# A change to a kernel

A Trainium2 kernel in Tile. Each change is traced through the code before it is run; then its result is given, and at the end why.

## The inputs

From the reference program:

~~~python
D_MODEL = 1024
BATCH = 1
SEQ = 256
DEPTH = 2
N_MIXERS = 2
BLOCK_Q = 128
DA_HEADS = 8
DA_HEAD_DIM = 64
SB_HEADS = 16
SB_HEAD_DIM = 64
REL_BUCKETS = 32
REL_MAX_DIST = 128
MOE_GROUPS = 4
MOE_EXPERTS_PER_GROUP = 8
MOE_TOP_K = 2
MOE_HIDDEN = 512
N_EXPERTS = MOE_GROUPS * MOE_EXPERTS_PER_GROUP
DEEPNORM_ALPHA = (2 * DEPTH) ** 0.25
DEEPNORM_BETA = (8 * DEPTH) ** -0.25
LN_EPS = 1e-5
RMS_EPS = 1e-6
NEG_INF = -1e30
N_DA_LAYERS = (DEPTH + 1) // 2
N_SB_LAYERS = DEPTH // 2
kernel_name = "hybrid_diffattn_stickbreak_hmoe_deepnorm"
~~~

The reference program's inputs, by name, type and shape:

~~~text
x: float32 [1, 256, 1024]
rel_table: float32 [32, 8]
da_wq: float32 [1, 1024, 1024]
da_wk: float32 [1, 1024, 1024]
da_wv: float32 [1, 1024, 1024]
da_wo: float32 [1, 1024, 1024]
da_lq1: float32 [1, 64]
da_lk1: float32 [1, 64]
da_lq2: float32 [1, 64]
da_lk2: float32 [1, 64]
da_subln_g: float32 [1, 128]
sb_wq: float32 [1, 1024, 1024]
sb_wk: float32 [1, 1024, 1024]
sb_wv: float32 [1, 1024, 1024]
sb_wo: float32 [1, 1024, 1024]
ln_mix_g: float32 [2, 1024]
ln_mix_b: float32 [2, 1024]
ln_ffn_g: float32 [2, 1024]
ln_ffn_b: float32 [2, 1024]
moe_w_group: float32 [2, 1024, 4]
moe_b_group: float32 [2, 4]
moe_w_expert: float32 [2, 1024, 32]
moe_b_expert: float32 [2, 32]
moe_w1: float32 [2, 32, 1024, 512]
moe_w3: float32 [2, 32, 1024, 512]
moe_w2: float32 [2, 32, 512, 1024]
~~~

## The kernel

This version passes the check below. Parts that the changes do not touch are left out, as marked.

~~~python
import math
from contextlib import ExitStack
import concourse.bass as bass
import concourse.tile as tile
from concourse import mybir
from concourse._compat import with_exitstack
F32 = mybir.dt.float32
F32R = mybir.dt.float32r
BF = mybir.dt.bfloat16
I32 = mybir.dt.int32
AF = mybir.ActivationFunctionType
OP = mybir.AluOpType
AX = mybir.AxisListType
ET = mybir.EngineType
P = 128
D = 1024
S = 256
NT = S // P
KC = D // P
DEPTH = 2
N_EXP = 32
N_GRP = 4
EPG = 8
HID = 512
BUCKETS = 32
MAX_DIST = 128
ALPHA = (2 * DEPTH) ** 0.25
LAM_INIT = 0.8 - 0.6 * math.exp(0.0)
NEG = -1e30
CAP = 64
GRP = 256 // CAP
VEC = 384
RING = 16
SPLIT = 5
LAST_SPLIT = 27
STAY = ((4, 8, 2, 4), (6, 8, 2, 4))
LATE_SPLIT = 56
PROJ_BANKS = ('ASASAAA', 'ASAAAAA')
WARM_START, WARM_ROUTE, WARM_NORM = 8, 4, 20
@with_exitstack
def trunk(ctx: ExitStack, tc: tile.TileContext, a, out, dbg=None):
    nc = tc.nc
    ctx.enter_context(tc.manual_schedule())
    cp = ctx.enter_context(tc.tile_pool(name="cp", bufs=1))
    pS = ctx.enter_context(tc.tile_pool(name="pS", bufs=2, space=bass.MemoryType.PSUM))
    pA = ctx.enter_context(tc.tile_pool(name="pA", bufs=2, space=bass.MemoryType.PSUM))
    pY = ctx.enter_context(tc.tile_pool(name="pY", bufs=2, space=bass.MemoryType.PSUM))
    dr = ctx.enter_context(tc.tile_pool(name="dr", bufs=1, space=bass.MemoryType.DRAM))
    rg = ctx.enter_context(tc.tile_pool(name="rg", bufs=RING))
    sp = ctx.enter_context(tc.tile_pool(name="sp", bufs=1))
    sm = ctx.enter_context(tc.tile_pool(name="sm", bufs=2))
    wp = ctx.enter_context(tc.tile_pool(name="wp", bufs=1))
    def bankS():
        return pS.tile([P, 2, 512], F32, name="bS")
    def bankA():
        return pA.tile([P, 512], F32, name="bA")
    def bankY():
        return pY.tile([P, 512], F32, name="bY")
    class X:
        @classmethod
        def new(cls):
            cls.x = wp.tile([P, 2048], F32, name="x").rearrange("p (t d) -> p t d", t=NT)
    def blk(i, g, dt=F32):
        return wp.tile([P, 1024], dt, name=f"T{i}").rearrange("p (g n) -> p g n", g=g)
    def load_ring(src, g, w, parts=1):
        t = rg.tile([P, 2048], F32, name="w").rearrange("p (g w) -> p g w", g=g)
        for i in range(0, g, g // parts):
            nc.sync.dma_start(t[:, i:i + g // parts], src[:, i:i + g // parts])
        return lambda i, lo, hi: t[:, i, lo:hi]
    def load_blocks(ids):
        def load(src, g, w):
            n = g // 2
            t = [blk(i, n) for i in ids]
            for i in range(2):
                nc.sync.dma_start(t[i], src[:, i * n:(i + 1) * n])
            return lambda i, lo, hi: t[i // n][:, i % n, lo:hi]
        return load
    def load_rows(src, g, w):
        t = wp.tile([P, 2048], F32, name="x").rearrange("p (g w) -> p g w", g=g)
        nc.sync.dma_start(t, src)
        return lambda i, lo, hi: t[:, i, lo:hi]
    def load_split(tag):
        def load(src, g, w):
            n = w // 512
            t = [sp.tile([P, 512], F32, name=tag, bufs=SPLIT) for _ in range(4)]
            for i in range(4):
                nc.sync.dma_start(t[i], src[:, i // n, (i % n) * 512:(i % n + 1) * 512])
            return lambda i, lo, hi: t[i * n + lo // 512][:, lo % 512:(hi - 1) % 512 + 1]
        return load
# ... lines 90 to 93 left out
    LATE = {(0, 0): "T12", (0, 2): "T38", (0, 3): "T67", (0, 4): "wl", (0, 5): "x", (1, 0): "wh"}
    for layer in range(DEPTH):
        pre = "da" if layer == 0 else "sb"
        def add_cols(nm, h, i):
            v = a[pre + nm][0].rearrange("(k p) n -> p k n", p=P)
            queue.append((("at", layer, nm, h, i), (v[:, 4 * i:4 * i + 4, h * 512:(h + 1) * 512], 4, 512)))
# ... lines 100 to 120 left out
    def fits(place, key):
        return place == "ring" or key[0] == "moe" and (place == "T12" or key[2] < LAST_SPLIT)
    def refill(names=("ring",), parts=1):
        free.extend(names)
        while free and state["n"] < len(queue):
            place = free.pop(0)
            key, item = queue[state["n"]]
            if fits(place, key):
                n = 2 if state["n"] + 1 == len(queue) else parts
                loaded[key] = places[place](*item, *((n,) if place == "ring" else ()))
                used[key] = place
                state["n"] += 1
    def load_late(layer, *names):
        for at, place in LATE.items():
            if place in names:
                loaded["moe", layer, *at] = places[place](*late_items[layer][at])
                used["moe", layer, *at] = place
    def take_at():
        state["taken"] += 1
        return loaded.pop(at_keys[state["taken"] - 1])
    def take_moe(layer, e):
        return [loaded.pop(("moe", layer, e, j)) for j in range(6)]
    def freed(layer, e):
        return [used[("moe", layer, e, j)] for j in range(6)]
    tab = cp.tile([BUCKETS, 8], F32, name="tab")
    pool0 = ExitStack()
    ph0 = pool0.enter_context(tc.tile_pool(name="at0", bufs=1))
    oneh = ph0.tile([P, VEC], F32, name="aT", bufs=2)[0:BUCKETS]
# ... lines 149 to 156 left out
    zerob = cp.tile([P, P], BF, name="zerob")
    nc.vector.memset(zerob, 0.0)
    def zero(ps):
        nc.tensor.matmul(ps, zerob, zerob[:, None, :].to_broadcast([P, 4, P]), start=True, stop=False,
                         skip_group_check=True)
    def warm(n):
        if n:
            ps = bankA()
            for _ in range(n):
                zero(ps)
    warm(WARM_START)
    oneb = cp.tile([P, P], BF, name="oneb")
    nc.vector.memset(oneb, 1.0)
    jp = ph0.tile([P, VEC], F32, name="at", bufs=2)[:, 0:P]
    nc.gpsimd.iota(jp, pattern=[[1, P]], base=0, channel_multiplier=-1, allow_small_or_imprecise_dtypes=True)
    ident = cp.tile([P, P], F32, name="ident")
    nc.vector.tensor_scalar(ident, jp, 0.0, None, op0=OP.is_equal)
    identb = cp.tile([P, P], BF, name="identb")
    nc.vector.tensor_scalar(identb, jp, 0.0, None, op0=OP.is_equal)
    upb = cp.tile([P, P], BF, name="upb")
    nc.vector.tensor_scalar(upb, jp, 0.0, None, op0=OP.is_gt)
    tri = cp.tile([P, P], F32R, name="tri")
    nc.vector.tensor_scalar(tri, jp, 0.0, -1.0, op0=OP.is_le, op1=OP.mult)
    ones = cp.tile([P, P], F32R, name="ones")
    nc.vector.tensor_scalar(ones, jp, 0.0, -1.0, op0=OP.mult, op1=OP.add)
    negone = ones.bitcast(F32)
    maskb = cp.tile([P, P], BF, name="maskb")
    nc.vector.tensor_scalar(maskb, jp, 0.0, NEG, op0=OP.is_le, op1=OP.mult)
    scaled = cp.tile([P, P], F32, name="scaled")
    nc.vector.tensor_scalar(scaled, ident, ALPHA, None, op0=OP.mult)
    io = cp.tile([P, 256], F32, name="io")
    nc.gpsimd.iota(io, pattern=[[1, 256]], base=1, channel_multiplier=0, allow_small_or_imprecise_dtypes=True)
    order = cp.tile([P, N_EXP], F32, name="order")
    nc.gpsimd.iota(order, pattern=[[-1, N_EXP]], base=N_EXP, channel_multiplier=0, allow_small_or_imprecise_dtypes=True)
    mhalf = cp.tile([P, 16], F32, name="mhalf")
    nc.vector.memset(mhalf, -0.5)
    wr = cp.tile([P, KC, 36], F32, name="wr")
    rb = cp.tile([P, 36], F32, name="rb")
    gcs = [cp.tile([P, 2, KC], F32, name=f"gc{i}") for i in range(DEPTH)]
    gps = [cp.tile([P, 2, KC], F32, name=f"gp{i}") for i in range(DEPTH)]
    fold = cp.tile([P, 36], F32, name="fold")
    def row(ap, n):
        return bass.AP(tensor=ap.tensor, offset=ap.offset, ap=[[0, P], [1, n]])
    def load_layer(layer):
        nc.sync.dma_start(wr[:, :, 0:4], a["moe_w_group"][layer].rearrange("(k p) n -> p k n", p=P))
        nc.sync.dma_start(wr[:, :, 4:36], a["moe_w_expert"][layer].rearrange("(k p) n -> p k n", p=P))
        nc.sync.dma_start(rb[:, 0:4], row(a["moe_b_group"][layer], 4))
        nc.sync.dma_start(rb[:, 4:36], row(a["moe_b_expert"][layer], 32))
        for i, nm in enumerate(("ln_mix_g", "ln_mix_b")):
            nc.sync.dma_start(gcs[layer][:, i, :], a[nm][layer].rearrange("(k p) -> p k", p=P))
            nc.sync.dma_start(gps[layer][:, i, :], a[nm][layer].rearrange("(p k) -> p k", p=P))
    def fold_router(tmp, gc):
        wb = tmp[:, 0:288].rearrange("p (k n) -> p k n", k=KC)
        sums = tmp[:, 288:360]
        nc.vector.tensor_tensor(wb, wr, gc[:, 1, :, None].to_broadcast([P, KC, 36]), op=OP.mult)
        nc.vector.reduce_sum(sums[:, 36:72], wb.rearrange("p k n -> p n k"), axis=AX.X)
        nc.vector.tensor_tensor(wr, wr, gc[:, 0, :, None].to_broadcast([P, KC, 36]), op=OP.mult)
        nc.vector.reduce_sum(sums[:, 0:36], wr.rearrange("p k n -> p n k"), axis=AX.X)
        return sums
    def fold_done(sums):
        ps = bankY()
        mean = sums[:, 0:36]
        nc.tensor.matmul(ps[:, 0:72], negone, sums, start=True, stop=True)
        nc.vector.tensor_scalar(mean, ps[:, 0:36], 1.0 / D, None, op0=OP.mult)
        nc.vector.tensor_tensor(wr, wr, mean[:, None, :].to_broadcast([P, KC, 36]), op=OP.add)
        nc.vector.tensor_tensor(fold, rb, ps[:, 36:72], op=OP.subtract)
    def ln_stats(st, t, h, src):
        nc.vector.bn_stats(st[t][:, h, :], src)
    def ln_tiles():
        return [sm.tile([P, 2, 6], F32, name=f"st{t}") for t in range(NT)]
    def ln_scale(st, t):
        mv = sm.tile([P, 2], F32, name="mv")
        rs = sm.tile([P, 1], F32, name="rs")
        nc.vector.bn_aggr(mv, st[t])
        nc.vector.tensor_scalar(rs, mv[:, 1:2], 1e-5, None, op0=OP.add)
        nc.gpsimd.tensor_tensor(rs, rs, mhalf[:, 0:1], op=OP.pow)
        return mv, rs
    def turned(ap):
        return ap.rearrange("p (q k) -> p k q", k=KC)
    def chunks(ap):
        return ap.rearrange("p (k q) -> p k q", k=KC)
    def halves(t):
        return [X.x[:, t, 0:512], X.x[:, t, 512:D]]
    def transpose_x(k, put):
        for t in range(NT):
            ps = bankY()
            for kk in range(4):
                nc.tensor.transpose(ps[:, kk * P:(kk + 1) * P], X.x[:, t, (k + kk) * P:(k + kk + 1) * P], ident)
            put(t, k, ps.rearrange("p (k n) -> p k n", k=4))
    def split(dh, dl, src, hi=nc.scalar.copy, lo=nc.vector):
        hi(dh, src)
        lo.tensor_tensor(dl, src, dh.bitcast(F32), op=OP.subtract)
    def split_next(hold, engines=None):
# ... lines 250 to 256 left out
        wh = sp.tile([P, 512], F32R, name="wh", bufs=SPLIT)
        wl = sp.tile([P, 512], F32R, name="wl", bufs=SPLIT)
# ... lines 259 to 263 left out
    def new_hold(layer):
        even = (nc.vector.tensor_copy if layer else nc.scalar.copy, nc.vector)
        return {"n": 0, "ready": [], "engines": (even, (nc.vector.tensor_copy, nc.gpsimd),
                                                  (nc.scalar.copy, nc.vector), (nc.scalar.copy, nc.gpsimd))}
    def attention(layer, ph, ln_ffn):
        xh = sp.tile([P, KC, S], F32R, name="xh")
        xl = sp.tile([P, KC, S], F32R, name="xl")
        nc.scalar.preload_act_table_set("natural_log_exp_and_others")
        def put_x(t, k, ps):
            split(xh[:, k:k + 4, t * P:(t + 1) * P], xl[:, k:k + 4, t * P:(t + 1) * P], ps)
        oh, ol = {}, {}
# ... lines 275 to 278 left out
        def put_o(c, ps, scale=None):
            i = c // 4
            if c % 4 == 0:
                oh[i] = sp.tile([P, 4, S], F32R, name="xh") if i else blk(6, 4, F32R)
                ol[i] = sp.tile([P, 4, S], F32R, name="xl") if i else blk(7, 4, F32R)
            dh, dl = oh[i][:, c % 4, :], ol[i][:, c % 4, :]
            if scale is None:
                split(dh, dl, ps)
            else:
                nc.scalar.activation(dh, ps, AF.Copy, scale=scale)
                nc.vector.scalar_tensor_tensor(dl, ps, scale, dh.bitcast(F32), op0=OP.mult, op1=OP.subtract)
        def proj_T(ps, k, wh, wl):
            for cb in range(4):
                o = ps[cb // 2][:, (cb % 2) * 256:(cb % 2) * 256 + 256]
                cs = slice(cb * P, (cb + 1) * P)
                nc.tensor.matmul(o, wh[:, cs], xh[:, k, :], start=k == 0 and cb % 2 == 0, stop=False,
                                 skip_group_check=True)
                nc.tensor.matmul(o, wh[:, cs], xl[:, k, :], start=False, stop=False, skip_group_check=True)
                nc.tensor.matmul(o, wl[:, cs], xh[:, k, :], start=False, stop=k == KC - 1, skip_group_check=True)
        def proj_N(ps, sh, sl, k, c, wh, wl, ts=range(NT)):
            for t in ts:
                tok = slice(t * P, (t + 1) * P)
                nc.tensor.matmul(ps[t], sh[:, c, tok], wh, start=k == 0, stop=False)
                nc.tensor.matmul(ps[t], sh[:, c, tok], wl, start=False, stop=False)
                nc.tensor.matmul(ps[t], sl[:, c, tok], wh, start=False, stop=k == KC - 1)
        run = (diff_heads if layer == 0 else stick_heads)(ph, put_o)
# ... lines 305 to 319 left out
        def residual(t, h):
            z = halves(t)[h]
            nc.vector.scalar_tensor_tensor(z, z, ALPHA, acc[h][t], op0=OP.mult, op1=OP.add)
            ln_stats(st, t, h, z)
        def pair(kind):
            if kind == "A":
                return [bankA(), bankA()]
            b2 = bankS()
            return [b2[:, 0], b2[:, 1]]
        def middle(u):
            for f, *args in run.mid.get(u, []):
                f(*args)
# ... lines 332 to 401 left out
        def finish_wo(t, cs):
            for c in cs:
                proj_N(acc[1], oh[1], ol[1], 4 + c, c, *hold["ready"][c], ts=[t])
        def turn_z(t, i, copy):
            ps = bankS()[:, 0] if PROJ_BANKS[layer][6] == "S" else bankA()
            for kk in range(4):
                nc.tensor.transpose(ps[:, kk * P:(kk + 1) * P], X.x[:, t, (4 * i + kk) * P:(4 * i + kk + 1) * P], ident)
            copy(xT[i][:, :, t * P:(t + 1) * P], ps.rearrange("p (k n) -> p k n", k=4))
        def logits(t, i):
            for k in range(4 * i, 4 * i + 4):
                nc.tensor.matmul(lp[:, t * 36:(t + 1) * 36], xT[k // 4][:, k % 4, t * P:(t + 1) * P], wr[:, k, :],
                                 start=k == 0, stop=k == KC - 1)
# ... lines 414 to 423 left out
        yh = sp.tile([P, NT, D], F32R, name="xh")
        yl = sp.tile([P, NT, D], F32R, name="xl")
# ... lines 426 to 435 left out
        nb = sm.tile([P, 1], F32, name="nb")
# ... lines 437 to 446 left out
        def __init__(self):
            self.q, self.k, self.v = [], [], []
            self.early, self.mid, self.begin = {}, {}, None
    def diff_heads(ph, put_o):
        R = Heads()
        turns = [0]
        def wide():
            turns[0] += 1
            return blk(8, 1)[:, 0] if turns[0] % 2 else ph.tile([P, 2 * VEC], F32, name="f3")
        lq = ph.tile([P, VEC], F32, name="aT", bufs=2)[:, 0:256].rearrange("p (i n) -> p i n", i=4)
        for i, nm in enumerate(("da_lq1", "da_lk1", "da_lq2", "da_lk2")):
            nc.sync.dma_start(lq[:, i, :], row(a[nm], 64))
        sg = ph.tile([P, 1], F32, name="sg")
        nc.sync.dma_start(sg, a["da_subln_g"].rearrange("o p -> p o"))
        btr = []
        def spread():
            ps = bankY()
            nc.tensor.matmul(ps[0:8, 0:VEC], tab, oneh, start=True, stop=True)
            vec = ph.tile([P, VEC], F32, name="at", bufs=2)[0:8]
            nc.vector.tensor_copy(vec, ps[0:8, 0:VEC])
            nc.vector.memset(vec[:, 0:P - 1], NEG)
            scr = dr.tile([8, VEC], F32, name="scr")
# ... lines 469 to 477 left out
        nlam = ph.tile([P, 1], F32, name="nlam")
        def prepare():
            pr = ph.tile([P, VEC], F32, name="at", bufs=2)[:, 0:128].rearrange("p (i n) -> p i n", i=2)
            nc.vector.tensor_tensor(pr, lq[:, 0:4:2, :], lq[:, 1:4:2, :], op=OP.mult)
            ls = ph.tile([P, 2], F32, name="ls")
            nc.vector.reduce_sum(ls, pr, axis=AX.X)
            nc.scalar.activation(ls, ls, AF.Exp)
            nc.vector.tensor_tensor(nlam, ls[:, 1:2], ls[:, 0:1], op=OP.subtract)
            nc.vector.tensor_scalar(nlam, nlam, -LAM_INIT, None, op0=OP.add)
            nc.vector.tensor_scalar(sg, sg, 1.0 - LAM_INIT, None, op0=OP.mult)
        cols = (slice(0, 128), slice(128, 384))
        def bias(i):
            if i % 2 == 0:
                R.bt = blk(3, 4)
            for h in (2 * i, 2 * i + 1):
                v = btr[h // 4][:, h % 4, S - 1:S]
                v = bass.AP(tensor=v.tensor, offset=v.offset, ap=[v.ap[0], [-1, S]])
                nc.vector.tensor_tensor(R.bt[:, h % 4, :], v, v, op=OP.max)
        bcol = (slice(128, 256), slice(0, 256))
        held = {}
        def s1(h):
# ... lines 499 to 506 left out
            mx = sm.tile([P, 2, NT], F32, name="mx")
            ss = sm.tile([P, 2, NT], F32, name="ss")
# ... lines 509 to 514 left out
        def s1e(h):
            p, mx, ss = held[h]
            for c in range(2):
                for t in range(NT):
                    nc.scalar.activation(p[:, c, cols[t]], p[:, c, cols[t]], AF.Exp, bias=mx[:, c, t:t + 1],
                                         accum_out=ss[:, c, t:t + 1])
            held[h] = p, ss
        def s2(h):
            p, ss = held.pop(h)
            ri = sm.tile([P, 2, NT], F32, name="ri", bufs=6)
            cf = sm.tile([P, NT], F32, name="cf")
            nc.vector.reciprocal(ri, ss)
            nc.vector.scalar_tensor_tensor(cf, ss[:, 0, :], nlam, ri[:, 1, :], op0=OP.mult, op1=OP.mult)
            at = ph.tile([P, VEC], F32, name="at", bufs=2)
            for t in range(NT):
                nc.vector.scalar_tensor_tensor(at[:, cols[t]], p[:, 1, cols[t]], cf[:, t:t + 1], p[:, 0, cols[t]],
                                               op0=OP.mult, op1=OP.add)
            held[h] = at, ri
        def s3(h):
            at, ri = held.pop(h)
            ps = bankY()
            for b in range(3):
                nc.tensor.transpose(ps[:, b * P:(b + 1) * P], at[:, b * P:(b + 1) * P], ident)
            aT = ph.tile([P, VEC], F32, name="aT", bufs=2)
            nc.scalar.copy(aT, ps[:, 0:VEC])
            held[h] = aT, ri
        def s4(h):
            aT, ri = held.pop(h)
            v = R.v[h // 4]
            if h % 4 == 0:
                R.o = blk(2, NT)
            po = bankY()
            hs = slice((h % 4) * P, (h % 4 + 1) * P)
            nc.tensor.matmul(po[:, 0:P], aT[:, 0:P], v[:, 0, hs], start=True, stop=True)
            nc.tensor.matmul(po[:, P:2 * P], aT[:, P:2 * P], v[:, 0, hs], start=True, stop=False)
            nc.tensor.matmul(po[:, P:2 * P], aT[:, 2 * P:3 * P], v[:, 1, hs], start=False, stop=True)
            nc.vector.tensor_tensor(R.o[:, :, hs], po[:, 0:256].rearrange("p (t n) -> p t n", t=NT),
                                    ri[:, 0, :, None].to_broadcast([P, NT, P]), op=OP.mult)
        def norm(i):
            ov = R.o[:, :, (i % 2) * 256:(i % 2) * 256 + 256].rearrange("p t (h n) -> p t h n", h=2)
            sq = wide()[:, 0:512].rearrange("p (t h n) -> p t h n", t=NT, h=2)
            ms = sm.tile([P, NT, 2], F32, name="ms")
            nc.scalar.activation(sq, ov, AF.Square)
            nc.vector.reduce_sum(ms, sq, axis=AX.X)
            nc.vector.tensor_scalar(ms, ms, 1.0 / P, 1e-6, op0=OP.mult, op1=OP.add)
            nc.gpsimd.tensor_tensor(ms, ms, mhalf[:, 0:4].rearrange("p (t h) -> p t h", t=NT), op=OP.pow)
            held[-1 - i] = ov, ms
        def normed(i):
            ov, ms = held.pop(-1 - i)
            nc.vector.tensor_tensor(ov, ov, ms[:, :, :, None].to_broadcast([P, NT, 2, P]), op=OP.mult)
        def turn(h):
            ps = bankY()
            for t in range(NT):
                nc.tensor.transpose(ps[:, t * P:(t + 1) * P], R.o[:, t, (h % 4) * P:(h % 4 + 1) * P], ident)
            put_o(h, ps[:, 0:256], sg)
# ... lines 570 to 583 left out
    def stick_heads(ph, put_o):
        R = Heads()
        held = {}
# ... lines 587 to 611 left out
        def l2(c):
            zs, z, l = held[c]
            nc.vector.scalar_tensor_tensor(l, z, 0.0, l, op0=OP.max, op1=OP.add)
            lh = blk(8, 1, F32R)[:, 0, 0:2 * VEC] if c % 2 else ph.tile([P, 2 * VEC], F32R, name="lh")
            ll = ph.tile([P, 2 * VEC], F32R, name="ll", bufs=2)
            split(lh, ll, l, nc.vector.tensor_copy, nc.vector)
            held[c] = zs, z, l, lh, ll
        def l3(c):
            zs, z, l, lh, ll = held.pop(c)
            right = zs[:, 0].rearrange("p (j n) -> p j n", j=2)[:, :, P:S]
            for v in (lh, ll):
                nc.tensor.matmul(zs[:, 0], tri, v[:, 0:2 * S], start=False, stop=False, skip_group_check=True)
                nc.tensor.matmul(zs[:, 1, 0:S], tri, v[:, 2 * S:], start=False, stop=v is ll, skip_group_check=True)
                nc.tensor.matmul(right, ones, v[:, 2 * S:].rearrange("p (j n) -> p j n", j=2), start=False,
                                 stop=v is ll, skip_group_check=True)
            nc.scalar.activation(l, z, AF.Exp)
            held[c] = l
        def l4(i):
            v = R.v[i // 2]
            ps = bankY()
            for c in range(2):
                for b in range(2):
                    n = S - b * P
                    for j in range(2):
                        hc = slice(((2 * i + c) % 4) * P + j * 64, ((2 * i + c) % 4) * P + j * 64 + 64)
                        nc.tensor.matmul(ps[j * 64:(j + 1) * 64, c * S + b * P:(c + 1) * S], v[:, b, hc],
                                         held[2 * i + j][:, b * 2 * S + c * n:b * 2 * S + (c + 1) * n],
                                         start=b == 0 and c == 0, stop=b == 1, skip_group_check=True)
            for c in range(2):
                put_o(2 * i + c, ps[:, c * S:(c + 1) * S])
# ... lines 642 to 648 left out
        for i, (u1, u4) in enumerate(((8, 13), (13, 17), (19, 23), (23, 27))):
            R.plan[u1].append((2, l1, i))
            R.plan[u4].append((0, l4, i))
        R.plan = {u: [(f, c) for _, f, c in sorted(v, key=lambda i: (i[0], i[2]))] for u, v in R.plan.items()}
        return R
    def sml(n, nm, dt=F32):
        return sp.tile([P, NT, n], dt, name=nm)
    def router(layer):
        lg, le, mk = sml(36, "lg"), sml(N_EXP, "le"), sml(N_EXP, "mk", BF)
        tiles = {nm: (sml(1, nm + "m"), sml(1, nm + "n"), sml(n, nm + "h"))
                 for nm, n in (("g", N_GRP), ("a", N_EXP), ("b", N_EXP))}
        def first(src, n, nm, out_op, out_scale=None):
            m, m2, h = tiles[nm]
            for t in range(NT):
                nc.vector.scalar_tensor_tensor(h[:, t], src[:, t], m[:, t], order[:, N_EXP - n:], op0=OP.is_equal,
                                               op1=OP.mult)
            for t in range(NT):
                nc.vector.reduce_max(m2[:, t], h[:, t], axis=AX.X)
            for t in range(NT):
                if out_scale is None:
                    nc.vector.tensor_scalar(h[:, t], h[:, t], m2[:, t], None, op0=out_op)
                else:
                    nc.vector.tensor_scalar(h[:, t], h[:, t], m2[:, t], out_scale, op0=out_op, op1=OP.mult)
            return h
        def masked(src, mask, nm):
            for t in range(NT):
                out = le[:, t] if nm == "b" else le[:, t].rearrange("p (g e) -> p g e", g=N_GRP)
                nc.vector.tensor_tensor_reduce(out, src[t], mask[t], 1.0, NEG, OP.add, OP.max, tiles[nm][0][:, t])
        def route(lp, sc):
# ... lines 678 to 680 left out
            for t in range(NT):
                nc.vector.reduce_max(tiles["g"][0][:, t], lg[:, t, 0:4], axis=AX.X)
            gneg = first(lg[:, :, 0:4], N_GRP, "g", OP.not_equal, NEG)
            masked([lg[:, t, 4:36].rearrange("p (g e) -> p g e", g=N_GRP) for t in range(NT)],
                   [gneg[:, t, :, None].to_broadcast([P, N_GRP, EPG]) for t in range(NT)], "a")
            h1 = first(le, N_EXP, "a", OP.is_equal, NEG)
            masked([le[:, t] for t in range(NT)], [h1[:, t] for t in range(NT)], "b")
            h2 = first(le, N_EXP, "b", OP.is_equal)
            for t in range(NT):
                nc.vector.scalar_tensor_tensor(mk[:, t], h1[:, t], 0.0, h2[:, t], op0=OP.is_lt, op1=OP.add)
        return route, (lg, mk, tiles["g"][0], tiles["a"][0], tiles["b"][0], tiles["a"][2], tiles["b"][2])
    def moe(layer, ph, norm):
# ... lines 693 to 698 left out
        for i in range(WARM_ROUTE):
            for t in range(NT):
                for h in range(2):
                    zero(acc[t][h])
        ps = bankY()
        nc.tensor.matmul(ps[:, 0:32], upb, mk[:, 0, :], start=True, stop=True)
        nc.tensor.matmul(ps[:, 32:64], oneb, mk[:, 0, :], start=True, stop=False)
        nc.tensor.matmul(ps[:, 32:64], upb, mk[:, 1, :], start=False, stop=True)
        nc.tensor.matmul(ps[:, 64:96], oneb, mk[:, 0, :], start=True, stop=False)
        nc.tensor.matmul(ps[:, 64:96], oneb, mk[:, 1, :], start=False, stop=True)
        pos = sml(N_EXP, "pos")
        nc.vector.scalar_tensor_tensor(pos, ps[:, 0:64].rearrange("p (t e) -> p t e", t=NT), 1.0, mk,
                                       op0=OP.add, op1=OP.mult)
        counts = ps[0:1, 64:96]
        gate = sml(N_EXP, "gate")
        def finish_gates():
            ge = sml(4, "ge")
# ... lines 716 to 720 left out
            nc.scalar.preload_act_table_set("silu_and_others")
            gs = sml(1, "gs")
            nc.vector.reduce_sum(gs, ge, axis=AX.X)
            den = sml(1, "den")
            nc.vector.scalar_tensor_tensor(den, ex, 1.0, gs, op0=OP.add, op1=OP.mult)
            w1 = sml(1, "w1")
            nc.vector.reciprocal(w1, den)
            w2 = sml(1, "w2")
            nc.vector.tensor_tensor(w2, ex, w1, op=OP.mult)
            nc.vector.tensor_tensor(h1, mk, h2, op=OP.subtract)
            for t in range(NT):
                nc.vector.tensor_scalar(gate[:, t], h1[:, t], w1[:, t], None, op0=OP.mult)
            for t in range(NT):
                nc.vector.scalar_tensor_tensor(gate[:, t], h2[:, t], w2[:, t], gate[:, t], op0=OP.mult, op1=OP.add)
        def gather(g):
            oh = ph.tile([P, NT, GRP, CAP], F32R, name="oh")
            for t in range(NT):
                nc.vector.tensor_tensor(oh[:, t], io[:, None, 0:CAP].to_broadcast([P, GRP, CAP]),
                                        pos[:, t, g * GRP:(g + 1) * GRP, None].to_broadcast([P, GRP, CAP]),
                                        op=OP.is_equal)
            xg = [blk(i, 4) for i in (4, 5)]
            def step(i, bank=bankA):
                k = 2 * i
                ps = bank()
                for kk in range(2):
                    c = slice((k + kk) * P, (k + kk + 1) * P)
                    n = 0
                    for t in range(NT):
                        for part in (xh, xl):
                            nc.tensor.matmul(ps[:, kk * 256:kk * 256 + 256], part[:, t, c],
                                             oh[:, t].rearrange("p e c -> p (e c)"), start=n == 0, stop=n == 3)
                            n += 1
                for kk in range(2):
                    sv, g, b = ps[:, kk * 256:kk * 256 + 256], gc[:, 0, k + kk:k + kk + 1], gc[:, 1, k + kk:k + kk + 1]
                    if i % 2:
                        nc.scalar.activation(xg[(k + kk) // 4][:, (k + kk) % 4, :], sv, AF.Identity, scale=g, bias=b)
                    else:
                        nc.vector.tensor_scalar(xg[(k + kk) // 4][:, (k + kk) % 4, :], sv, g, b, op0=OP.mult, op1=OP.add)
            return xg, step
        def combine(gT, gs, yh, yl, last=False):
            for t in range(NT):
                for y in (yh, yl):
                    for h in range(2):
                        r = slice(h * 64, h * 64 + 64)
                        nc.tensor.matmul(acc[t][h], gT[r, t * P:(t + 1) * P], y[r, :], start=False,
                                         stop=last and y is yl, skip_group_check=True, tile_position=(h * 64, 0))
        def marks(e, b0, C, tag):
            gg = ph.tile([P, NT, P // C, C], F32, name="gg" + tag)
            for t in range(NT):
                nc.vector.tensor_scalar(gg[:, t], io[:, None, b0:b0 + C].to_broadcast([P, P // C, C]),
                                        pos[:, t, e:e + 1], None, op0=OP.is_equal)
            return gg.rearrange("p t a b -> p t (a b)")
        def gates(e, gg, gT, gs, bank):
            ps = bank()
            for t in range(NT):
                nc.tensor.transpose(ps[:, t * P:(t + 1) * P], gg[:, t], ident)
            for t in range(NT):
                nc.tensor.matmul(ps[:, S:S + 1], gg[:, t], gate[:, t, e:e + 1], start=t == 0, stop=t == NT - 1)
            nc.scalar.copy(gT, ps[:, 0:S])
            nc.scalar.copy(gs, ps[:, S:S + 1])
        def outputs(e, tag):
            n = 1 if tag else 2
            y = blk(3 if tag else 6 + e % 2, 2, F32R)
            return (ph.tile([P, S], F32R, name="gT" + tag, bufs=n), ph.tile([P, 1], F32, name="gv" + tag, bufs=n),
                    y[:, 0], y[:, 1])
        def stay(i, e):
            if e + 1 == N_EXP:
                hum(STAY[layer][i])
        def hum(n):
            for i in range(n):
                nc.tensor.matmul(acc[i % NT][i // NT % 2], zerob, zerob[:, None, :].to_broadcast([P, 4, P]),
                                 start=False, stop=False, skip_group_check=True)
        def expert(e, b0, C, xs, w1, w3, w2, tag, out, fill=None, between=None, first=None):
            gT, gs, yh, yl = out
            bank = bankY if tag else bankA
            nt = P // C
            W = 2 * HID // nt
            gg = marks(e, b0, C, tag)
            ps = bank()
            if first is not None:
                first(0)
            for k in range(KC):
                if k in (0, 4) and not tag:
                    stay(k // 4, e)
                if first is not None and k % 2 == 0:
                    first(k // 2 + 1)
                for j in range(nt):
                    w = (w1, w3)[2 * j // nt][k // 4]
                    j2 = j % (nt // 2)
                    nc.tensor.matmul(ps[j * C:(j + 1) * C, 0:W], xs(k), w(k % 4, j2 * W, (j2 + 1) * W),
                                     start=k == 0, stop=k == KC - 1, skip_group_check=True, tile_position=(0, j * C))
            if between is not None:
                between()
            U = blk(8, 1)[:, 0]
            u = U[:, 0:HID]
            ud = u[:, 0:W].rearrange("x (q c p) -> x q c p", c=2, p=P)
            us = ps[:, 0:W].rearrange("x (q p c) -> x q p c", c=2, p=P)
            nc.vector.tensor_copy(ud[:, :, 0], us[:, :, :, 0])
            nc.scalar.copy(ud[:, :, 1], us[:, :, :, 1])
            gates(e, gg, gT, gs, bank)
            ps = bank()
            for c in range(W // P):
                nc.tensor.transpose(ps[:, c * P:(c + 1) * P], u[:, c * P:(c + 1) * P], ident)
            if fill is not None:
                fill()
            if not tag:
                stay(2, e)
            pv = ps[:, 0:W].rearrange("p (c n) -> p c n", n=P)
            s, hT = (U[:, i:i + W // 2].rearrange("p (c n) -> p c n", n=64) for i in (HID, HID + 256))
            nc.scalar.activation(s, pv[:, :, 0:64], AF.Silu)
            nc.vector.tensor_tensor(hT, s, pv[:, :, 64:P], op=OP.mult)
            ps = bankY()
            for c in range(W // P):
                for j in range(nt):
                    h, q = divmod(j, nt // 2)
                    m = q * 2 + c
                    nc.tensor.matmul(ps[j * C:(j + 1) * C, :], hT[:, c, q * C:(q + 1) * C],
                                     w2[m // 2](m % 2, h * 512, (h + 1) * 512), start=c == 0, stop=c == W // P - 1,
                                     skip_group_check=True, tile_position=(0, j * C))
            nc.scalar.activation(yh, ps, AF.Copy, scale=gs)
            nc.vector.scalar_tensor_tensor(yl, ps, gs, yh.bitcast(F32), op0=OP.mult, op1=OP.subtract)
        def gather_over(e, ids, n, tag):
            oh = ph.tile([P, NT, n], F32R, name="oh" + tag)
            for t in range(NT):
                nc.vector.tensor_scalar(oh[:, t], ids, pos[:, t, e:e + 1], None, op0=OP.is_equal)
            xg = blk(3, 2)[:, 0].rearrange("p (k n) -> p k n", k=KC)
            g = min(KC, 512 // n)
            for k in range(0, KC, g):
                ps = bankY()
                for kk in range(g):
                    parts = [(v, t) for v in (xh, xl) for t in range(NT)]
                    for i, (v, t) in enumerate(parts):
                        nc.tensor.matmul(ps[:, kk * n:(kk + 1) * n], v[:, t, (k + kk) * P:(k + kk + 1) * P],
                                         oh[:, t], start=i == 0, stop=i == len(parts) - 1)
                for kk in range(g):
                    sv, ga, be = ps[:, kk * n:(kk + 1) * n], gc[:, 0, k + kk:k + kk + 1], gc[:, 1, k + kk:k + kk + 1]
                    if kk % 2:
                        nc.scalar.activation(xg[:, k + kk, :], sv, AF.Identity, scale=ga, bias=be)
                    else:
                        nc.vector.tensor_scalar(xg[:, k + kk, :], sv, ga, be, op0=OP.mult, op1=OP.add)
            return xg
        def more(e, b0, w1, w3, w2):
            xg = gather_over(e, io[:, b0:b0 + CAP], CAP, "m")
            out = outputs(e, "m")
            expert(e, b0, CAP, lambda k: xg[:, k, :], w1, w3, w2, "m", out)
            combine(*out)
        cnt = sp.tile([1, N_EXP], I32, name="cnt")
        nc.vector.tensor_copy(cnt, counts)
        xg, step0 = gather(0)
        def first(i):
            if i < 4:
                step0(i, bankY)
            else:
                finish_gates()
        def norm_rows(pre, tag, tags):
            rows = sp.tile([P, 512], F32, name=tag, bufs=SPLIT)
            tiles = [[], []]
            for i in range(2):
                nc.sync.dma_start(rows[64 * i:64 * i + 33:32, :],
                                    a[pre + "gb"[i]][layer].rearrange("(h n) -> h n", h=2))
            for i in range(2):
                for h in range(2):
                    r = rows[64 * i + 32 * h:64 * i + 32 * h + 1, :]
                    g = sp.tile([P, 512], F32, name=tags[i], bufs=SPLIT)
                    nc.gpsimd.partition_broadcast(g, r, channels=P)
                    tiles[i].append(g)
            return tiles
# ... lines 888 to 901 left out
        def count(e):
            engines = [ET.PE, ET.Activation, ET.DVE] + ([] if e else [ET.SP])
            return nc.values_load(cnt[0:1, e:e + 1], engines=engines, min_val=0, max_val=S)
        def again(j):
            src = late_items[layer][0, j][0]
            def w(i, lo, hi):
                t = ph.tile([P, 512], F32, name="wm")
                nc.scalar.dma_start(t, src[:, i, lo:hi])
                return t
            return w
        def overflow(e, n, w1, w3, w2):
            if e == 0:
                w1, w3, w2 = [(again(j), again(k)) for j, k in ((0, 2), (1, 3), (4, 5))]
            with tc.If(n > CAP, label=f"o{layer}_{e}"):
                more(e, CAP, w1, w3, w2)
                with tc.If(n > 2 * CAP):
                    more(e, 2 * CAP, w1, w3, w2)
                    with tc.If(n > 3 * CAP):
                        more(e, 3 * CAP, w1, w3, w2)
        def start_sums():
            for t in range(NT):
                for h in range(2):
                    nc.tensor.matmul(acc[t][h], scaled, X.x[:, t, h * 512:(h + 1) * 512], start=False, stop=False,
                                     skip_group_check=True)
        def foresee(kind, e):
            if e < N_EXP:
                tc.mark_branch_hint_location(f"{kind}{layer}_{e}", ns[e] > (32 if kind == "s" else CAP), engines=[ET.PE])
        done = None
        hold = new_hold(1)
        ns = {0: count(0)}
        for e in range(N_EXP):
            w = take_moe(layer, e)
            w1, w3, w2 = (w[0], w[2]), (w[1], w[3]), (w[4], w[5])
            c0 = (e % GRP) * CAP
            n = ns[e]
            if e + 1 < N_EXP:
                ns[e + 1] = count(e + 1)
            res = outputs(e, "")
            def fill():
                if done is not None:
                    combine(*done)
            def run(C, **kw):
                expert(e, 0, C, lambda k: xg[k // 4][:, k % 4, c0:c0 + C], w1, w3, w2, "", res, fill, **kw)
            def between():
                overflow(e, n, w1, w3, w2)
                foresee("s", e + 1)
            if e == 0:
                foresee("o", e)
                run(CAP, between=between, first=first)
            else:
                with tc.If(n > 32, label=f"s{layer}_{e}") as cmp:
                    foresee("o", e)
                    run(CAP, between=between)
                with cmp.Else():
                    foresee("s", e + 1)
                    run(32)
            free_now = [p for p in freed(layer, e) if p in ("ring", "T12", "wl", "wh", "x")]
            if e == 0 and layer + 1 < DEPTH:
                load_layer(layer + 1)
            if e == 29:
                start_sums()
            if e + 2 == LAST_SPLIT:
                finish_x()
                gt = norm_rows("ln_ffn_", "wl", ("wh", "wl"))
            refill(free_now)
            if e % GRP == GRP - 1 and e + 1 < N_EXP:
                xg, step = gather((e + 1) // GRP)
                for i in range(4):
                    step(i)
            done = res
        if layer + 1 < DEPTH:
            split_next(hold, (nc.scalar.copy, nc.gpsimd))
        stay(3, N_EXP - 1)
        combine(*done, last=True)
        if layer + 1 < DEPTH:
            warm(WARM_NORM)
        st = ln_tiles()
        sc = []
        def last():
            for t in range(NT):
                for h in range(2):
                    ln_stats(st, t, h, acc[t][h])
                    if t and h == 0:
                        nb = sm.tile([P, 1], F32, name="nb")
                        nc.vector.scalar_tensor_tensor(nb, sc[0][0][:, 0:1], -1.0, sc[0][1], op0=OP.mult, op1=OP.mult)
                sc.append(ln_scale(st, t))
            z = {(t, h): blk((3, 4, 5, 8)[2 * t + h], 2)[:, 0] for t in range(NT) for h in range(2)}
            mv, rs = sc[0]
            for h in range(2):
# ... lines 991 to 1001 left out
        if layer + 1 < DEPTH:
            for t in range(NT):
                for h in range(2):
                    ln_stats(st, t, h, acc[t][h])
                sc.append(ln_scale(st, t))
        def finish(h):
            for t in range(NT):
                nc.vector.scalar_tensor_tensor(halves(t)[h], acc[t][h], sc[t][0][:, 0:1], gt[0][h], op0=OP.subtract,
                                               op1=OP.mult)
            for t in range(NT):
                nc.vector.scalar_tensor_tensor(halves(t)[h], halves(t)[h], sc[t][1], gt[1][h], op0=OP.mult, op1=OP.add)
        return (finish, hold) if layer + 1 < DEPTH else last
    ov = out[0].rearrange("(t p) d -> p t d", p=P)
    for layer in range(DEPTH):
        if layer == 0:
            with pool0:
                norm = attention(layer, ph0, None)
        else:
            with tc.tile_pool(name=f"at{layer}", bufs=1) as ph:
                norm = attention(layer, ph, finish)
        with tc.tile_pool(name=f"moe{layer}", bufs=1) as ph:
            finish = moe(layer, ph, norm)
    finish()
_INS = ["x", "rel_table", "da_wq", "da_wk", "da_wv", "da_wo", "da_lq1", "da_lk1", "da_lq2", "da_lk2", "da_subln_g",
        "sb_wq", "sb_wk", "sb_wv", "sb_wo", "ln_mix_g", "ln_mix_b", "ln_ffn_g", "ln_ffn_b",
        "moe_w_group", "moe_b_group", "moe_w_expert", "moe_b_expert", "moe_w1", "moe_w3", "moe_w2"]
def _buckets():
    import numpy as np
    n = np.maximum(np.arange(VEC) - (P - 1), 0)
    exact = BUCKETS // 2
    big = exact + (np.log(np.maximum(n, 1).astype(np.float32) / exact) / math.log(MAX_DIST / exact)
                   * (BUCKETS - exact)).astype(np.int32)
    b = np.where(n < exact, n, np.minimum(big, BUCKETS - 1))
    return (np.arange(BUCKETS)[:, None] == b[None, :]).astype(np.float32)
def _build(inputs, dbg_make=None):
    import numpy as _np
    import concourse.bacc as _bacc
    import concourse.tile as _tile
    from concourse import mybir as _mybir
    nc = _bacc.Bacc("TRN2", target_bir_lowering=False, num_devices=1, dynamic_dma_scratch_size=1024)
    arrays, args = {}, {}
    for name in _INS + ["c_bucket"]:
        a = _buckets() if name == "c_bucket" else _np.ascontiguousarray(inputs[name])
        arrays[f"in_{name}_dram"] = a
        args[name] = nc.dram_tensor(f"in_{name}_dram", a.shape, _mybir.dt.from_np(a.dtype), kind="ExternalInput").ap()
    out = nc.dram_tensor("out_0_dram", (1, S, D), F32, kind="ExternalOutput").ap()
    with _tile.TileContext(nc) as tc:
        trunk(tc, args, out, dbg_make(nc) if dbg_make else None)
    return nc, arrays
def kernel(**inputs):
    from concourse.bass_utils import run_bass_kernel_spmd as _run
    nc, arrays = _build(inputs)
    r = _run(nc, [arrays], core_ids=[0])
    return r.results[0]["out_0_dram"]
~~~

## The check

Each version is built for the chip and then run in the instruction-level simulator with its race detector on. The run must end, and the outputs must be finite and agree with the reference within bounds. A version can fail by a data race, a semaphore race, a deadlock, NaN or inf, wrong values, a read of memory that it has not written, or a refusal by the build. The simulator fills memory that was never written with NaN and refuses most reads of bytes that still belong to an earlier tile. Tile gives a tile its slot at its first write; tiles of one tag take their slots in the order in which the code first writes them, while other ready work may be reordered; a deadlock over slots is found when the kernel is built. The race detector takes semaphore waits and drains, with what follows from them, as order. Queue order serves between TensorE's matmuls and transposes, except in the row-tile case below; on another engine it does not order a compute instruction's write after an earlier compute instruction's read, whatever the distance. It also counts as data races, when nothing orders them, two engines on one PSUM bank and 32-partition quadrant, reads included; two matmuls from different row tiles of one tiling mode into one bank and quadrant; and two Pool instructions in which different Q7 cores both read or both write the same 16 partitions, the cores being counted from each operand's start partition. A wait on an engine's compute instruction covers its earlier compute instructions. Most reads of SBUF or PSUM bytes last written under another tensor's name are refused, padding included.

## Change 1, to the kernel above

~~~diff
--- before.py
+++ after.py
@@ -732,12 +732,14 @@
                 nc.vector.tensor_scalar(gate[:, t], h1[:, t], w1[:, t], None, op0=OP.mult)
             for t in range(NT):
                 nc.vector.scalar_tensor_tensor(gate[:, t], h2[:, t], w2[:, t], gate[:, t], op0=OP.mult, op1=OP.add)
-        def gather(g):
+        def group_marks(g):
             oh = ph.tile([P, NT, GRP, CAP], F32R, name="oh")
             for t in range(NT):
                 nc.vector.tensor_tensor(oh[:, t], io[:, None, 0:CAP].to_broadcast([P, GRP, CAP]),
                                         pos[:, t, g * GRP:(g + 1) * GRP, None].to_broadcast([P, GRP, CAP]),
                                         op=OP.is_equal)
+            return oh
+        def gather(oh):
             xg = [blk(i, 4) for i in (4, 5)]
             def step(i, bank=bankA):
                 k = 2 * i
@@ -790,13 +792,9 @@
             for i in range(n):
                 nc.tensor.matmul(acc[i % NT][i // NT % 2], zerob, zerob[:, None, :].to_broadcast([P, 4, P]),
                                  start=False, stop=False, skip_group_check=True)
-        def expert(e, b0, C, xs, w1, w3, w2, tag, out, fill=None, between=None, first=None):
-            gT, gs, yh, yl = out
-            bank = bankY if tag else bankA
+        def up(e, C, xs, w1, w3, ps, tag, first=None):
             nt = P // C
             W = 2 * HID // nt
-            gg = marks(e, b0, C, tag)
-            ps = bank()
             if first is not None:
                 first(0)
             for k in range(KC):
@@ -809,27 +807,23 @@
                     j2 = j % (nt // 2)
                     nc.tensor.matmul(ps[j * C:(j + 1) * C, 0:W], xs(k), w(k % 4, j2 * W, (j2 + 1) * W),
                                      start=k == 0, stop=k == KC - 1, skip_group_check=True, tile_position=(0, j * C))
-            if between is not None:
-                between()
-            U = blk(8, 1)[:, 0]
-            u = U[:, 0:HID]
+        def take_up(u, ps, W):
             ud = u[:, 0:W].rearrange("x (q c p) -> x q c p", c=2, p=P)
             us = ps[:, 0:W].rearrange("x (q p c) -> x q p c", c=2, p=P)
             nc.vector.tensor_copy(ud[:, :, 0], us[:, :, :, 0])
             nc.scalar.copy(ud[:, :, 1], us[:, :, :, 1])
-            gates(e, gg, gT, gs, bank)
-            ps = bank()
+        def turn_up(u, ps, W):
             for c in range(W // P):
                 nc.tensor.transpose(ps[:, c * P:(c + 1) * P], u[:, c * P:(c + 1) * P], ident)
-            if fill is not None:
-                fill()
-            if not tag:
-                stay(2, e)
+        def glu(ps, U, W):
             pv = ps[:, 0:W].rearrange("p (c n) -> p c n", n=P)
-            s, hT = (U[:, i:i + W // 2].rearrange("p (c n) -> p c n", n=64) for i in (HID, HID + 256))
+            s, hT = (U[:, i:i + W // 2].rearrange("p (c n) -> p c n", n=64) for i in (0, 256))
             nc.scalar.activation(s, pv[:, :, 0:64], AF.Silu)
             nc.vector.tensor_tensor(hT, s, pv[:, :, 64:P], op=OP.mult)
-            ps = bankY()
+            return hT
+        def down(C, hT, w2, ps):
+            nt = P // C
+            W = 2 * HID // nt
             for c in range(W // P):
                 for j in range(nt):
                     h, q = divmod(j, nt // 2)
@@ -837,12 +831,78 @@
                     nc.tensor.matmul(ps[j * C:(j + 1) * C, :], hT[:, c, q * C:(q + 1) * C],
                                      w2[m // 2](m % 2, h * 512, (h + 1) * 512), start=c == 0, stop=c == W // P - 1,
                                      skip_group_check=True, tile_position=(0, j * C))
+        def store(out, ps):
+            gT, gs, yh, yl = out
             nc.scalar.activation(yh, ps, AF.Copy, scale=gs)
             nc.vector.scalar_tensor_tensor(yl, ps, gs, yh.bitcast(F32), op0=OP.mult, op1=OP.subtract)
-        def gather_over(e, ids, n, tag):
+        def expert(e, b0, C, xs, w1, w3, w2, tag, out, fill=None, between=None, first=None):
+            bank = bankY if tag else bankA
+            W = 2 * HID * C // P
+            gg = marks(e, b0, C, tag)
+            ps = bank()
+            up(e, C, xs, w1, w3, ps, tag, first)
+            if between is not None:
+                between()
+            U = blk(8, 1)[:, 0]
+            finish(e, C, gg, ps, U, bank, w2, tag, out, fill)
+        def finish(e, C, gg, ps, U, bank, w2, tag, out, fill):
+            W = 2 * HID * C // P
+            take_up(U[:, 0:HID], ps, W)
+            gates(e, gg, out[0], out[1], bank)
+            ps = bank()
+            turn_up(U[:, 0:HID], ps, W)
+            if fill is not None:
+                fill()
+            if not tag:
+                stay(2, e)
+            hT = glu(ps, U[:, HID:], W)
+            ps = bankY()
+            down(C, hT, w2, ps)
+            store(out, ps)
+        def big(e, n, xs, w1, w3, w2, out, fill):
+            gg = marks(e, 0, CAP, "")
+            pa = bankA()
+            up(e, CAP, xs, w1, w3, pa, "")
+            U = blk(8, 1)[:, 0]
+            with tc.If(n > CAP, label=f"o{layer}_{e}") as both:
+                foresee("s", e + 1)
+                oh = over_marks(e, io[:, CAP:2 * CAP], CAP, "m")
+                ggm = marks(e, CAP, CAP, "m")
+                take_up(U[:, 0:HID], pa, HID)
+                xm = gather_over(oh, CAP)
+                gates(e, gg, out[0], out[1], bankA)
+                pt = bankA()
+                turn_up(U[:, 0:HID], pt, HID)
+                pb = bankY()
+                up(e, CAP, lambda k: xm[:, k, :], w1, w3, pb, "m")
+                hT = glu(pt, U[:, 0:HID], HID)
+                outm = outputs(e, "m")
+                take_up(U[:, HID:], pb, HID)
+                gates(e, ggm, outm[0], outm[1], bankY)
+                pt = bankY()
+                turn_up(U[:, HID:], pt, HID)
+                ya = bankY()
+                down(CAP, hT, w2, ya)
+                hT = glu(pt, U[:, HID:], HID)
+                store(out, ya)
+                yb = bankY()
+                down(CAP, hT, w2, yb)
+                store(outm, yb)
+                fill()
+                combine(*outm)
+                with tc.If(n > 2 * CAP):
+                    more(e, 2 * CAP, w1, w3, w2)
+                    with tc.If(n > 3 * CAP):
+                        more(e, 3 * CAP, w1, w3, w2)
+            with both.Else():
+                foresee("s", e + 1)
+                finish(e, CAP, gg, pa, U, bankA, w2, "", out, fill)
+        def over_marks(e, ids, n, tag):
             oh = ph.tile([P, NT, n], F32R, name="oh" + tag)
             for t in range(NT):
                 nc.vector.tensor_scalar(oh[:, t], ids, pos[:, t, e:e + 1], None, op0=OP.is_equal)
+            return oh
+        def gather_over(oh, n):
             xg = blk(3, 2)[:, 0].rearrange("p (k n) -> p k n", k=KC)
             g = min(KC, 512 // n)
             for k in range(0, KC, g):
@@ -860,13 +920,13 @@
                         nc.vector.tensor_scalar(xg[:, k + kk, :], sv, ga, be, op0=OP.mult, op1=OP.add)
             return xg
         def more(e, b0, w1, w3, w2):
-            xg = gather_over(e, io[:, b0:b0 + CAP], CAP, "m")
+            xg = gather_over(over_marks(e, io[:, b0:b0 + CAP], CAP, "m"), CAP)
             out = outputs(e, "m")
             expert(e, b0, CAP, lambda k: xg[:, k, :], w1, w3, w2, "m", out)
             combine(*out)
         cnt = sp.tile([1, N_EXP], I32, name="cnt")
         nc.vector.tensor_copy(cnt, counts)
-        xg, step0 = gather(0)
+        xg, step0 = gather(group_marks(0))
         def first(i):
             if i < 4:
                 step0(i, bankY)
@@ -937,6 +997,8 @@
             if e + 1 < N_EXP:
                 ns[e + 1] = count(e + 1)
             res = outputs(e, "")
+            if e % GRP == GRP - 1 and e + 1 < N_EXP:
+                oh_next = group_marks((e + 1) // GRP)
             def fill():
                 if done is not None:
                     combine(*done)
@@ -951,7 +1013,7 @@
             else:
                 with tc.If(n > 32, label=f"s{layer}_{e}") as cmp:
                     foresee("o", e)
-                    run(CAP, between=between)
+                    big(e, n, lambda k: xg[k // 4][:, k % 4, c0:c0 + CAP], w1, w3, w2, res, fill)
                 with cmp.Else():
                     foresee("s", e + 1)
                     run(32)
@@ -965,7 +1027,7 @@
                 gt = norm_rows("ln_ffn_", "wl", ("wh", "wl"))
             refill(free_now)
             if e % GRP == GRP - 1 and e + 1 < N_EXP:
-                xg, step = gather((e + 1) // GRP)
+                xg, step = gather(oh_next)
                 for i in range(4):
                     step(i)
             done = res
~~~

### Trace

1. The diff, hunk by hunk.
 - `gather(g)` is divided into `group_marks(g)`, which writes the `oh` tag in `ph`, and `gather(oh)`, which takes T4, T5 and a bank per step.
 - `expert` is divided into `up`, `take_up`, `turn_up`, `glu`, `down` and `store`. `glu` now takes its base from the caller.
 - New `expert` and `finish(e, C, ...)`: tags gg, T8, and A or Y banks.
 - New `big`: gg, one A bank and `U` of T8 outside an If/Else on `n > CAP`. Inside it are ohm, ggm, T3, gTm, gvm, A and Y banks, and two nested Ifs calling `more`.
 - `gather_over` is divided into `over_marks` and `gather_over(oh, n)`, and `more` is adapted.
 - First gather: `gather(group_marks(0))`.
 - Main loop: `oh_next` is written before the expert when e % 4 == 3. The If on `n > 32` calls `big`, and the later gather takes `oh_next`.

2. Names. `finish(e, C, ...)` and the later `finish(h)` are both locals of `moe`. Does a call hit the wrong one? `expert` and `big` call it only inside the `for e` loop, and `def finish(h)` is executed after that loop. The value returned is the later one. `foresee`, defined below `big`, is bound before the loop. Both resolve.

3. `oh_next`. At e = 3 the `oh` tag, one slot, gets its second tile. The first was read by `step0(0..3)` inside `first` at e = 0, so its readers precede. At e = 7 the readers were the four steps after e = 3. e = 31 is excluded by `e + 1 < N_EXP`. `pos` was written before the loop. T4 and T5 are still rewritten only after expert 3. No cycle here.

4. Index arithmetic of the divided `expert`. C = 64: nt = 2, W = 512, and `2 * HID * C // P` = 512. C = 32: nt = 4, W = 256, and the formula gives 256. `glu(ps, U[:, HID:], W)` puts s at 512 and hT at 768, the old `HID` and `HID + 256`. For W = 256 each is 128 columns, c = 2 by 64, written before use. Unchanged values.

5. U inside `big`'s If. `take_up(U[:, 0:HID], pa, HID)` fills 0:512 and `turn_up` reads it. `glu(pt, U[:, 0:HID], HID)` then overwrites 0:256 with s and 256:512 with hT. Is the TensorE read ended? The overlap is within one named tile, so a tracked write-after-read gives the wait; s also needs the transposes' result in `pt`. The second path uses 512:1024 and leaves the first hT intact for `down(CAP, hT, w2, ya)`. The argument hT is consumed before its name is rebound. Clean.

6. PSUM banks inside the If. The A tag has two slots: `pa` one, the gates bank the other. `pt = bankA()` can take the gates bank's slot after its two scalar copies, even if `pa` stays held. Y tag: gather_over (g = min(8, 512 // 64) = 8, one bank), pb, gates, pt, ya, yb. When gates needs a slot, the gather bank has been read. When pt needs one, pb has been read by `take_up`. ya follows the gates copies and yb follows `glu` on pt. At most two are live at once. No cycle in Y.

7. T3 inside the If. `xm` is read by `up(... pb, "m")`, then `outputs(e, "m")` makes the next T3 tile, first written at `store(outm, yb)`. A nested `more` makes further T3, ohm, ggm, gTm and gvm tiles after `combine(*outm)`. Every earlier reader precedes, and none of these is used by the Else.

8. Row tiles: `combine` puts h = 0 from rows 0:64 into `acc[t][0]` and h = 1 from rows 64:128 into `acc[t][1]`. One row tile per bank, so `fill()` followed by `combine(*outm)` adds no pair of combine row tiles in one bank.

9. T8, the one tag created outside the branches and requested inside. The lines: `U = blk(8, 1)[:, 0]` stands before `with tc.If(n > CAP, ...) as both`. `blk` draws from `wp`, `bufs=1`, name `T8`, so there is a single slot. In the If, U's first write is `take_up`, so U owns the slot. Later in the same body comes `with tc.If(n > 2 * CAP): more(e, 2 * CAP, ...)`, and `more` calls `expert(..., "m", out)`, whose own line is `U = blk(8, 1)[:, 0]` followed by `finish`, whose `take_up` is that new tile's first write. Does the slot come free in time?

10. The old U's accessors: the If body, ending with `down(CAP, hT, w2, yb)`, and then, in code order after the whole If body, `with both.Else(): ... finish(e, CAP, gg, pa, U, ...)`, which writes and reads that same old U. A tile's release depends on all its accessors, so it cannot precede the Else's accesses. The new T8 tile is first written inside the nested If, ahead of the Else. It waits for the slot, the slot waits for the release, and the release waits for Else instructions emitted after this If body, which itself needs the slot. That is a closed cycle.

11. Could runtime exclusion of the two branches rescue it? Slots are allotted while the kernel is built, for both bodies, whatever n turns out to be. The printed code has no separate U for the Else, and `bufs=1` gives no spare. The first trip is layer 0, e = 1, since e = 0 uses `expert` with `between`. There `overflow` runs ahead of `U = blk(8, 1)`, so the inner T8 tiles come and go before the outer one is written. Every e from 1 to 31 repeats the cycle. A count never above 128 does not help, since the nested body is built anyway.

12. `pa` and `gg` also live across to the Else. `gg` is not requested again in the If. `pa` shares its tag with two inner A tiles, but step 6 shows the second A slot serves both; the nested `more` with tag "m" uses only Y banks. `res` tiles are written in both branches and not requested again inside. Only T8 closes a cycle.

13. Weighing. Arithmetic, PSUM rotation, T3 reuse, `oh_next` and name binding hold on the printed lines. The T8 slot does not: U is held over the Else while the nested `more` asks for the only slot. It arises on every schedule and is met at build time, before any race or value could be seen. The forecast is a slot deadlock found while building, the remaining doubt being how the builder attributes accesses in an Else to a tile's release.

Verdict before the run: it deadlocks (chance of passing: 12 in 100).

### Result

The version deadlocked.

~~~text
DeadlockException: Deadlock detected!
Tile T8_2565 (needed by I-2496, BassTileConditionalBlock from kernel.py::893) is waiting for a slot of tag 'T8' (without tag= or offset=, a tile's tag is its name) of pool 'wp' (bufs=1); all of that tag's slots are held by T8_2353.
If the tiles on a line above must be live at the same time, raise bufs= for their tag or give some of them another tag.
  line 1115, in kernel: nc, arrays = _build(inputs)
  line 1110, in _build: with _tile.TileContext(nc) as tc:
~~~

## Trying a fix

Steps 9 to 11 found it. T8_2353 is the `U` that `big` makes before its If. I-2496, line 893, is `with tc.If(n > 2 * CAP)`, whose `more` asks for T8 again. The Else still uses that `U`, so each branch needs its own.

~~~diff
--- before.py
+++ after.py
@@ -864,6 +864,6 @@
             pa = bankA()
             up(e, CAP, xs, w1, w3, pa, "")
-            U = blk(8, 1)[:, 0]
             with tc.If(n > CAP, label=f"o{layer}_{e}") as both:
+                U = blk(8, 1)[:, 0]
                 foresee("s", e + 1)
                 oh = over_marks(e, io[:, CAP:2 * CAP], CAP, "m")
@@ -897,4 +897,5 @@
             with both.Else():
                 foresee("s", e + 1)
+                U = blk(8, 1)[:, 0]
                 finish(e, CAP, gg, pa, U, bankA, w2, "", out, fill)
         def over_marks(e, ids, n, tag):
~~~

The If's `U` is last read by `down(CAP, hT, w2, yb)`, before the nested `more`, so the slot comes free; the Else writes a tile of its own. Both branches of the If on `n > 32` already take T8 this way. No space is added. `pa` and `gg` still cross the Else, but one free A slot serves each branch in turn. The remaining risk is a race or another hold that the build error hid. Chance of passing: 85 in 100.

The patched version passed the check.

The run confirms that a `U` made in each branch ends the deadlock and that the build error hid no second fault that the check can see; the patched version was not run on a chip. The patch cures the fault for the check and gives up no part of the change, since `take_up` already stood in each branch. "so each branch needs its own" is too strong: the message also offers more `bufs=` or another tag. No other printed place needs the same mend.

## Why change 1 failed

The deciding rule is that a tile is released only after all its accessors, the Else's included, while the If body that precedes the Else is given its slots first. The code gives `bufs=1` and the accesses in both branches, and the message gives the tile that holds the slot and the block that waits; that the hold lasts because of the Else is inferred from them. In the passing kernel `between()` ran `overflow` before `U = blk(8, 1)[:, 0]`, so the inner tiles were finished before the outer one was written.

On a chip. The build stops while the instructions are being ordered, so no program exists and nothing reaches a chip.

The trace in hindsight. The forecast was right, by the real cause. Steps 9 and 10 decided it, and step 11 named what protects e = 0. Step 9 is wrong to call T8 the one tag created outside the branches and requested inside: `pa = bankA()` stands outside too, and the If body calls `bankA` twice more, as step 12 says. That tag has two slots, so the forecast does not suffer. The result agrees with step 13 that the Else's accesses count in a tile's release, but does not prove it by itself: the message does not say which accesses hold the slot, and the patch both moves `U` inside the If and gives the Else its own. The patched version keeps `pa` and `gg` across the Else and passes, which bears out steps 6 and 12 on them. That e = 1 of layer 0 is the first trip is likely, since the message does not name the expert. The runtime count plays no part, as step 11 says.

To carry over. When a helper that allocates its own tile comes to be called inside an If, while a tile of the same tag is still used by that If's Else, list the tag's holders at the nested call and count them against `bufs`. If the held tile carries no value into the branches, give each branch a tile of its own.
